# A change to a kernel

A Trainium2 kernel in raw Bass. Each change is traced through the code before it is run; then its result is given, and at the end why.

## The inputs

From the reference program:

~~~python
D_MODEL = 1024
BATCH = 1
SEQ = 512
DEPTH = 1
CHUNK = 64
Q_BLOCK = 128
HEAD_DIM = 64
H_DIFF = 4
H_FOX = 6
H_CHUNK = 6
N_PREV_CHUNKS = 8
REL_CLIP = 128
D_FF = 2816
CONV_WIDTH = 3
PLE_DIM = 256
EPS = 1e-6
NEG_INF = -1e30
W_DIFF = H_DIFF * HEAD_DIM
W_FOX = H_FOX * HEAD_DIM
W_CHUNK = H_CHUNK * HEAD_DIM
MIX_WIDTH = W_DIFF + W_FOX + W_CHUNK
IN_SIZES = (W_DIFF,) * 5 + (W_FOX,) * 3 + (H_FOX,) + (W_CHUNK,) * 3
IN_COLS = sum(IN_SIZES)
IN_SPLITS = tuple(int(c) for c in np.cumsum(IN_SIZES)[:-1])
ALIBI_SLOPES = tuple(2.0 ** (-8.0 * (h + 1) / H_DIFF) for h in range(H_DIFF))
SSD_EXPAND = 2
D_SSD = SSD_EXPAND * D_MODEL
SSD_HEADDIM = 64
SSD_HEADS = D_SSD // SSD_HEADDIM
SSD_GROUPS = 8
SSD_STATE = 128
SSD_CONV = 4
SSD_CHUNK = 128
D_XBC = D_SSD + 2 * SSD_GROUPS * SSD_STATE
POOL_WINDOWS = (2, 4, 8, 16)
POOL_GROUPS = len(POOL_WINDOWS)
D_POOL = D_MODEL
POOL_GDIM = D_POOL // POOL_GROUPS
N_BRANCHES = 2
N_EXPERTS = 64
TOP_K = 8
N_EXPERT_GROUPS = 8
def setup_inputs(seed=0):
    out = dict(first_inputs(seed))
    for name, value in second_inputs(seed + 1).items():
        if name != "x":
            out[name + "_2"] = value
    return out
def setup_inputs(seed=0):
    import zlib
    import numpy as np
    out = dict(_drawn_inputs(seed))
    spreads = {}
    factors = {'rel_bias': 3.892,
     'ln_ple': 3.96,
     'norm_mix_g_2': 6.093,
     'conv_b_2': 48.312,
     'D_skip_2': 64.0,
     'ssd_norm_g_2': 51.416,
     'pool_scale_2': 20.559,
     'final_norm_g_2': 7.783,
     'conv_b': 3.03,
     'norm_ffn_g_2': 8.0,
     'router_bias_2': 8.0}
    for name, (base, spread) in spreads.items():
        noise = np.random.default_rng([zlib.crc32(name.encode()), seed]).standard_normal(out[name].shape)
        drawn = base * np.exp(spread * noise) if base else spread * noise
        out[name] = __import__('jax').numpy.asarray(drawn.astype(out[name].dtype))
    for name, factor in factors.items():
        out[name] = (out[name] * factor).astype(out[name].dtype)
    return out
~~~

## The kernel

This version passes the check below. Parts that the changes do not touch are left out, as marked.

~~~python
import math
from contextlib import ExitStack
import concourse.bass as bass
from concourse import mybir
P = 128
T = 512
D = 1024
KD = D // P
TT = T // P
HD = 64
N_DIFF, N_FOX, N_CHUNK = 4, 6, 6
HEADS = N_DIFF + N_FOX + N_CHUNK
FF = 2816
FT = FF // P
# ... lines 15 to 48 left out
RING = NSLOT * PANEL
# ... lines 50 to 56 left out
def two_blocks(nc, A, out_T, u_rows, y_rows):
# ... lines 58 to 63 left out
    with ctx:
# ... lines 65 to 67 left out
        def S(name):
            if name not in sems:
                sems[name] = ctx.enter_context(nc.semaphore(name))
            return sems[name]
# ... lines 72 to 82 left out
        small = sb("small", [P, 192])
# ... lines 84 to 113 left out
        ROW_SUM = small[:, 88:168]
        RECIP = small[:, 168:172]
# ... lines 116 to 118 left out
        NORM_INV = RECIP
# ... lines 120 to 123 left out
        att = lay(RING, qk=(20, T), V=(TT, D), tab_diff=(N_DIFF, T), tab_chunk=(N_CHUNK, T),
                  F8=(T,), t=(6, T), pt2=(TT, T))
        TABLES = RING + 20 * T + TT * D
        F8_AT = TABLES + (N_DIFF + N_CHUNK) * T
        fgt = lay(F8_AT - 2 * T, x=(T,), l=(T,))
        NORMED = inv
        def pt_slot(u):
            return sq[:, u % 8, :] if u % 8 < 4 else att["pt2"][:, u % 8 - 4, :]
# ... lines 132 to 195 left out
        PLAN_COLS, _ = places([(name, 1) for name in ("lane", "pos", "free", "pairs", "minus", "half", "back", "expert", "last",
# ... lines 197 to 204 left out
        PLAN = {name: first for name, (first, _) in PLAN_ROWS.items()}
# ... lines 206 to 221 left out
        N_QK = 20
        PRODUCTS, _ = places([("z", N_QK + 5 * TT + 1), ("wo", KD), ("up", 2 * FT), ("down", 12), ("ple", 2 * KD),
                              ("x", 9), ("pool", KD), ("ssd", 6 * SG), ("gates", 16), ("ssd_out", 4),
                              ("pool_out", KD), ("wo2", KD), ("router", 1)])
        PRODUCTS = {name: first for name, (first, _) in PRODUCTS.items()}
# ... lines 227 to 252 left out
        Z_PANELS = [(0, 256), (256, 512), (512, 768), (768, 1024), (1024, 1280), (1280, 1536), (1536, 1792),
# ... lines 254 to 269 left out
        for kind, *_ in Z_GROUPS:
# ... lines 271 to 341 left out
        for i, (copies, _, _) in enumerate(PANELS):
            counted[SLOT_OF[i]] += 16 * len(copies)
            ARRIVED.append(counted[SLOT_OF[i]])
        W_UNITS, _ = places([("z", len(Z_PANELS)), ("wo", 4), ("up", FT), ("down", 12), ("ple", 4), ("in2", len(IN2_UNITS)),
                             ("pool_out", 4), ("wo2", 4)])
        W_UNITS = {name: first for name, (first, _) in W_UNITS.items()}
        W_LOW, _ = places([("z", len(Z_PANELS)), ("wo", 4), ("up", FT), ("down", 12), ("ple", 4), ("in2", len(IN2_TILES)),
                           ("pool_out", 4), ("wo2", 4)])
        W_LOW = {name: first for name, (first, _) in W_LOW.items()}
        def in2_part(u, of):
            n, width, _ = IN2_UNITS[u]
# ... lines 353 to 398 left out
        UNITS, MAPS, SCORED = [], [], []
        for v in range(STEPS):
            pair, qt = divmod(v, TT)
            if pair < N_DIFF // 2:
                maps = [(pair, 4 + pair), (2 + pair, 6 + pair)]
            elif pair < (N_DIFF + N_FOX) // 2:
                maps = [(6 + pair, 9 + pair)]
            else:
                maps = [(9 + pair, 12 + pair)]
            n = len(maps)
            for half in range(2):
                UNITS.append((2 * pair + half, qt, len(MAPS), n))
                SCORED += [len(MAPS) - n * half + 2 * j + half + 1 for j in range(n)]
                MAPS += maps
        UNIT_OF = [u for u, (_, _, _, n) in enumerate(UNITS) for _ in range(n)]
        def table(hh, qt):
            if hh < N_DIFF:
                whole = att["tab_diff"][:, hh, :]
            elif hh < N_DIFF + N_FOX:
                whole = const("causal")
            else:
                whole = att["tab_chunk"][:, hh - N_DIFF - N_FOX, :]
            return whole[:, T - P * (qt + 1):T]
        block = ctx.enter_context(nc.Block())
        @block.sync
        def _(sp):
            for i, (copies, _, _) in enumerate(PANELS):
                for j in BEFORE[i]:
                    if j >= 0:
                        sp.wait_ge(PANELS[j][1], PANELS[j][2])
                for dst, src in copies:
                    sp.dma_start(dst, src).then_inc(S(f"panel_in_slot{SLOT_OF[i]}"), 16)
            sp.wait_ge(S("mixed"), 3 * KD)
            sp.dma_start(moe["sgu"][:, :, 0:FE], A["ws_gate"].rearrange("(k p) n -> p k n", p=P)).then_inc(S("shared_in"), 16)
            sp.dma_start(moe["sgu"][:, :, FE:2 * FE], A["ws_up"].rearrange("(k p) n -> p k n", p=P)).then_inc(S("shared_in"), 16)
            sp.dma_start(moe["sdn"], A["ws_down"].rearrange("(k p) n -> p k n", p=P)).then_inc(S("shared_in"), 16)
            def load_run(m, first=False):
                e = sp.value_load(plan[0:1, bass.ds(m + PLAN["expert"], 1)], min_val=0, max_val=E - 1)
                lane = sp.value_load(plan[0:1, bass.ds(m + PLAN["lane"], 1)], min_val=0, max_val=3)
                free = sp.value_load(plan[0:1, bass.ds(m + PLAN["free"], 1)], min_val=1, max_val=MAX_BLOCKS)
                for name, through, k, dst in (("we_gate", "up_through", KD, moe["gu"][:, :, 0:KD * FE]),
                                              ("we_up", "up_through", KD, moe["gu"][:, :, KD * FE:2 * KD * FE]),
                                              ("we_down", "down_through", 2, moe["dn"])):
                    if not first:
                        sp.wait_ge(S(f"{name}_in"), m * 16)
                    sp.wait_ge(S(through), free)
                    sp.nop(nofuse=True)
                    sp.dma_start(dst[:, bass.ds(lane, 1), :].rearrange("p a f -> p (a f)"),
                                 A[name][bass.ds(e, 1)].rearrange("a (p k) n -> p (a k n)", k=k))\
                      .then_inc(S(f"{name}_in"), 16)
            sp.wait_ge(S("u_stored"), 16 * TT)
            for p in range(2):
                sp.wait_ge(S(f"y_added{p}"), 16)
            sp.wait_ge(S("second_zeroed"), 16 * (TT + 1))
            sp.wait_ge(S("plan_known"), 1)
            runs = sp.value_load(plan[0:1, PLAN["runs"]:PLAN["runs"] + 1], min_val=2, max_val=MAX_HALVES)
            pairs_but_one = sp.value_load(plan[0:1, PLAN["pairs"]:PLAN["pairs"] + 1], min_val=TT * TOP // 2 - 1,
                                            max_val=MAX_BLOCKS // 2 - 1)
            pairs = pairs_but_one + 1
            load_run(0, True)
            with sp.Fori(1, runs) as m:
                load_run(m)
            for p in range(2):
                sp.wait_ge(S(f"y_added{p}"), pairs * 16 + 16)
            for tt in range(TT):
                for n in range(2):
                    sp.dma_start(acc[n][:, tt, :], y_rows[n * Y_ROWS + tt * P:n * Y_ROWS + (tt + 1) * P, :])\
                      .then_inc(S(f"panel_in_slot{tt}"), 16)
            for tt in range(TT):
                for half in range(2):
                    sp.wait_ge(S("norm_out"), KD * NORM_OUT["n6"] + KD * tt + 4 * half + 4)
                    sp.dma_start(out_T[4 * half * P:4 * (half + 1) * P, tt * P:(tt + 1) * P].rearrange("(k p) n -> p k n", p=P),
                                 hn[:, 4 * half:4 * half + 4, tt * P:(tt + 1) * P]).then_inc(S("stored"), 16)
            sp.wait_ge(S("stored"), 16 * 2 * TT)
        @block.gpsimd
        def _(pool_eng):
            pool_eng.dma_start(cols[:, :], A["cols"]).then_inc(S("cols_in"), 16)
            for k in range(4):
                pool_eng.dma_start(h[:, 2 * k:2 * k + 2, :],
                                   A["x_T"][2 * k * P:(2 * k + 2) * P, :].rearrange("(k p) n -> p k n", p=P))\
                        .then_inc(S(f"x_in{k}"), 16)
                if k == 0:
                    pool_eng.dma_start(shp[:, :], A["shape_consts"]).then_inc(S("shp_in"), 16)
            for pn in range(len(Z_PANELS)):
                pool_eng.wait_ge(S("w_high"), pn + 1)
                pool_eng.tensor_tensor(z_weights(pn, "low"), z_weights(pn, "whole"), z_weights(pn, "high").bitcast(f32),
                                       ALU.subtract).then_inc(S("w_low"), 1)
            pool_eng.wait_ge(S("product"), PRODUCTS["z"] + len(Z_GROUPS))
# ... lines 487 to 492 stand in the diff
                    pool_eng.tensor_tensor(square_weights(name, u, "low"), square_weights(name, u, "whole"),
                                           square_weights(name, u, "high").bitcast(f32), ALU.subtract)\
                            .then_inc(S("w_low"), 1)
            low_weights("wo")
            for pair in range(FT):
                w = up_columns(pair, slot(up_panels[pair // 2], 512))
                pool_eng.wait_ge(S("w_high"), W_UNITS["up"] + pair + 1)
                pool_eng.tensor_tensor(up_low(pair), w, up_high(pair).bitcast(f32), ALU.subtract)\
                        .then_inc(S("w_low"), 1)
            for j in range(len(DOWN_UNITS)):
                pool_eng.wait_ge(S("w_high"), W_UNITS["down"] + j + 1)
                pool_eng.tensor_tensor(unit_weights(j, "low"), unit_weights(j, "whole"),
                                       unit_weights(j, "high").bitcast(f32), ALU.subtract).then_inc(S("w_low"), 1)
            pool_eng.wait_ge(S("product"), PRODUCTS["down"] + 12)
            pool_eng.dma_start(ple["pT"], A["p_T"].rearrange("(k p) n -> p k n", p=P)).then_inc(S("p_in"), 16)
            low_weights("ple")
            pool_eng.wait_ge(S("product"), PRODUCTS["ple"] + 2 * KD)
            pool_eng.memset(pool["x"][:, :, 0:PAD], 0.0).then_inc(S("pads"), 1)
            pool_eng.memset(pool["s"][:, :, 0:PAD], 0.0).then_inc(S("pads"), 1)
            for j, (u, i) in enumerate(IN2_TILES):
                pool_eng.wait_ge(S("w_high"), W_UNITS["in2"] + u + 1)
                pool_eng.tensor_tensor(in2_tile(j, "low"), in2_tile(j, "whole"), in2_tile(j, "high").bitcast(f32),
                                       ALU.subtract).then_inc(S("w_low"), 1)
            for k in range(KD):
                pool_eng.wait_ge(S("pooled_high"), k + 1)
                pool_eng.tensor_tensor(pooled_low[:, k, :], mix["pooled"][:, k, :], pooled_high_tile(k).bitcast(f32),
                                       ALU.subtract).then_inc(S("pooled_low"), 1)
            low_weights("pool_out")
            low_weights("wo2")
            pool_eng.wait_ge(S("product"), PRODUCTS["router"] + 1)
            pool_eng.memset(moe["zero"], 0.0).then_inc(S("zero_set"), 1)
            pool_eng.wait_ge(S("zero_set"), 1)
            for p in range(2):
                pool_eng.dma_start(y_rows[T + HD * p:T + HD * (p + 1), :], moe["zero"][0:HD, :])\
                        .then_inc(S(f"y_added{p}"), 16)
            for tt in range(TT + 1):
                pool_eng.dma_start(y_rows[Y_ROWS + tt * P:Y_ROWS + (tt + 1) * P, :], moe["zero"])\
                        .then_inc(S("second_zeroed"), 16)
            for tt in range(TT):
                pool_eng.wait_ge(S("sh_up"), tt + 1)
                if tt >= 2:
                    pool_eng.wait_ge(S("sh_ht"), tt - 1)
                pool_eng.tensor_tensor(moe["shid"][:, tt % 2, :], moe["ssg"][:, tt % 2, :], moe["sup"][:, tt % 2, :],
                                       ALU.mult).then_inc(S("sh_hid"), 1)
            def gather(b, p):
                pool_eng.tensor_copy(rows_in[p][:, :], moe["idx"][:, bass.ds(b, 1)]).then_inc(S("rows_known"), 1)
                pool_eng.wait_ge(S("rows_known"), b + 1)
                pool_eng.nop(nofuse=True)
                pool_eng.indirect_dma_start(moe["X"][:, p, :], None, u_rows[0:T, :], bass.IndirectOffsetOnAxis(rows_in[p][:, :], 0),
                                            bounds_check=T - 1, oob_is_err=False).then_inc(S(f"x_gathered{p}"), 16)
            def scatter(b, p, added):
                pool_eng.tensor_copy(rows_out[p][:, :], moe["out"][:, bass.ds(b, 1)]).then_inc(S("rows_back"), 1)
                pool_eng.wait_ge(S("rows_back"), b + 1)
                pool_eng.wait_ge(S("y_copied"), b * 2 + (2 * TT + 2))
                pool_eng.wait_ge(S(f"y_added{1 - p}"), added * 16)
                pool_eng.nop(nofuse=True)
                pool_eng.indirect_dma_start(y_rows, bass.IndirectOffsetOnAxis(rows_out[p][:, :], 0), moe["y"][:, p, :], None,
                                            compute_op=ALU.add).then_inc(S(f"y_added{p}"), 16)
            def weights(b, p):
                pool_eng.tensor_copy(moe["wcol"][:, p:p + 1], moe["ws"][:, bass.ds(b, 1)]).then_inc(S("w_known"), 1)
            pool_eng.wait_ge(S("blocks_known"), 3)
            pairs_but_one = pool_eng.value_load(plan[0:1, PLAN["pairs"]:PLAN["pairs"] + 1], min_val=TT * TOP // 2 - 1,
                                                max_val=MAX_BLOCKS // 2 - 1)
            pairs = pairs_but_one + 1
            pool_eng.wait_ge(S("u_stored"), 16 * TT)
            pool_eng.wait_ge(S("sh_gu"), TT)
            for p in range(2):
                gather(p, p)
                weights(p, p)
            for p in range(2):
                pool_eng.wait_ge(S("moe_tr"), 2 * p + 2)
                gather(2 + p, p)
            for p in range(2):
                pool_eng.wait_ge(S(f"shared_stored{p}"), 16 * TT // 2)
            pool_eng.wait_ge(S("second_zeroed"), 16 * (TT + 1))
            scatter(0, 0, 1)
            weights(2, 0)
            with pool_eng.Fori(2, pairs) as i:
                pool_eng.wait_ge(S("moe_tr"), i * 4 + (-2))
                gather(i * 2, 0)
# ... lines 573 to 583 left out
        def _(pe):
# ... lines 585 to 623 left out
            def norm_sums(name, parts):
                for n, k in enumerate(parts):
                    if k == "sum":
                        pe.wait_ge(S("norm_added"), 5 * NORMS[name])
                        squares = SQ_SUM
                    else:
                        pe.wait_ge(S("norm_sq"), KD * NORMS[name] + k + 1)
                        squares = sq[:, k % 4, :]
                    for tt in range(TT):
                        ins = nc.tensor.matmul(banks[NORM][:, tt:tt + 1], squares[:, tt * P:(tt + 1) * P],
                                               const("ones_d")[:, 0:1], start=n == tt == 0,
                                               stop=n == len(parts) - 1 and tt == TT - 1)
                    ins.then_inc(S("norm_sum"), 1)
            def norm_spread(name):
                pe.wait_ge(S("norm_inv"), NORMS[name] + 1)
                for tt in range(TT):
                    ins = nc.tensor.matmul(banks[NORM][:, tt * P:(tt + 1) * P], NORM_INV[:, tt:tt + 1].to_broadcast([P, P]),
                                           ident, start=True, stop=True)
                ins.then_inc(S("norm_spread"), 1)
            def normed(name, k):
                pe.wait_ge(S("norm_out"), KD * NORM_OUT[name] + k + 1)
            pe.wait_ge(S("shp_in"), 16)
            norm_sums("n1", range(KD))
            norm_spread("n1")
            j = 0
            pending = None
            def head_sum(j):
                pe.wait_ge(S("qk_sq"), j + 1)
                if j >= 2:
                    pe.wait_ge(S("qk_root"), j - 1)
                nc.tensor.matmul(banks[6 + j % 2][:, :], const("ones_h"), sq[:, j % 4, :], start=True,
                                 stop=True).then_inc(S("qk_sum"), 1)
            for t, (kind, pn, c, width) in enumerate(Z_GROUPS):
                pe.wait_ge(S("w_low"), pn + 1)
                if t >= 6:
                    pe.wait_ge(*Z_FREED[t - 6])
                high, low = z_weights(pn, "high"), z_weights(pn, "low")
                bank = banks[t % 6]
                if kind == "v":
                    now = slice(c * P, (c + 1) * P)
                    ins = split_product(bank[:, 0:width], lambda k: z_x_high[:, k, now], lambda k: x_low[:, k, now],
                                        lambda k: high[:, k, 0:width], lambda k: low[:, k, 0:width])
                else:
                    ins = staged_product(t, lambda n: (banks[n % 6][0:width, :],
                                                       lambda k: high[:, k, c + (n - t) * P:c + (n - t) * P + width],
                                                       lambda k: low[:, k, c + (n - t) * P:c + (n - t) * P + width]),
                                         lambda k: z_x_high[:, k, :], lambda k: x_low[:, k, :], 0)
                ins.then_inc(S("product"), 1)
                if pending is not None:
                    head_sum(pending)
                    pending = None
                if kind == "qk":
                    pending, j = j, j + 1
            if pending is not None:
                head_sum(pending)
            pe.wait_ge(S("qk_done"), N_QK)
            pe.wait_ge(S("v_done"), len(Z_GROUPS) - N_QK)
            pe.wait_ge(S("F_done"), 2)
            def scores(v):
                for j in range(UNITS[2 * v][3]):
                    for half in range(2):
                        hh, qt, first, n = UNITS[2 * v + half]
                        m = first + j
                        W = P * (qt + 1)
                        r = HD * half
                        fox = N_DIFF <= hh < N_DIFF + N_FOX
                        if m >= 4:
                            pe.wait_ge(S("t_done"), m - 3)
                        out = banks[m % 4][:, 0:W]
                        qi, ki = MAPS[m]
                        ins = nc.tensor.matmul(out, att["qk"][r:r + HD, qi, P * qt:P * qt + P],
                                               att["qk"][r:r + HD, ki, 0:W], start=True, stop=not fox)
                        if not fox:
                            ins.then_inc(S("s_scores"), 1)
                if fox:
                    for half in range(2):
                        hh, qt, m, _ = UNITS[2 * v + half]
                        r, f = HD * half, hh - N_DIFF
                        nc.tensor.matmul(banks[m % 4][:, 0:W], ident[r:r + N_FOX, r + f:r + f + 1].to_broadcast([N_FOX, P]),
                                         att["F8"][r:r + N_FOX, 0:W], start=False, stop=True).then_inc(S("s_scores"), 1)
# ... lines 704 to 710 stand in the diff
                    ins = nc.tensor.transpose(banks[4 + u % 2][:, kt * P:(kt + 1) * P], probs[:, kt * P:(kt + 1) * P], ident)
                ins.then_inc(S("tr_ready"), 1)
            def values(v):
                pair, qt = divmod(v, TT)
                pe.wait_ge(S("pt_done"), 2 * v + 2)
                if qt == 0 and pair >= 2:
                    pe.wait_ge(S("o_done"), pair - 1)
                for kt in range(qt + 1):
                    for half in range(2):
                        hh = 2 * pair + half
                        ins = nc.tensor.matmul(banks[6 + pair % 2][HD * half:HD * half + HD, qt * P:(qt + 1) * P],
                                               att["V"][:, kt, HD * hh:HD * hh + HD],
                                               pt_slot(2 * v + half)[:, kt * P:(kt + 1) * P], start=kt == 0, stop=kt == qt)
                ins.then_inc(S("o_ready"), 1)
            for v in range(STEPS + 3):
                if v < STEPS:
                    scores(v)
                if v >= 3:
                    values(v - 3)
                if 2 <= v < STEPS + 2:
                    transposes(2 * (v - 2))
                    transposes(2 * (v - 2) + 1)
            for i in range(2):
                pe.wait_ge(S("qk_sq"), N_QK + i + 1)
                nc.tensor.matmul(banks[i][:, :], const("ones_h"), sq[:, i, :], start=True,
                                 stop=True).then_inc(S("qk_sum"), 1)
            pe.wait_ge(S("o_done"), HEADS // 2)
            pe.wait_ge(S("qk_done"), N_QK + 2)
            for t in range(KD):
                pe.wait_ge(S("w_low"), W_LOW["wo"] + t // 2 + 1)
                if t >= 7:
                    pe.wait_ge(S("h_done"), t - 6)
                staged_product(t, square_tile("wo", lambda n: n % 7), lambda k: wo_x_high[:, k, :], lambda k: x_low[:, k, :],
                               KD, lambda k: (k - 2) % KD).then_inc(S("product"), 1)
            norm_sums("n2", ("sum", 6, 7))
            norm_spread("n2")
            def ada_columns(m):
                pe.wait_ge(S("ada_sum"), KD * (m + 1))
                for i in range(4):
                    ins = nc.tensor.matmul(banks[NORM][:, 4 * m + i:4 * m + i + 1],
                                           ffn["ada"][:, m % 2, P * i:P * i + P], ones[:, 0:1], start=True, stop=True)
                ins.then_inc(S("ada_columns"), 1)
            for i in range(2 * FT):
                pair = i // 2
                pe.wait_ge(S("w_low"), W_LOW["up"] + pair + 1)
                if i >= 6:
                    pe.wait_ge(S("taps"), 2 * (i - 5))
                high, low = up_high(pair), up_low(pair)
                staged_product(i, lambda n: (banks[n % 6][:, :], lambda k: high[:, k, n % 2, :], lambda k: low[:, k, n % 2, :]),
                               lambda k: x_high[:, k, :], lambda k: x_low[:, k, :], 2 * KD).then_inc(S("product"), 1)
                if i % 4 == 1 and i > 8:
                    ada_columns(i // 4 - 2)
            ada_columns(FT // 2 - 2)
            for j, (pn, k0, k1, t0) in enumerate(DOWN_UNITS):
                pe.wait_ge(S("w_low"), W_LOW["down"] + j + 1)
                for t in (t0, t0 + 1):
                    if t == 7 and k0 == 0:
                        pe.wait_ge(S("h_done"), KD + 1)
                    if j == 0:
                        w = [unit_weights(0, of)[:, :, P * t:P * t + P] for of in ("high", "low")]
                        high_pass(banks[t][:, :], lambda k: w[0][:, k, :], lambda k: w[1][:, k, :], hidden_high,
                                  (lambda k: pe.wait_ge(S("hid_high"), k + 1)) if t == 0 else None)
                        continue
                    for k in range(k0, k1):
                        if t == 0:
                            pe.wait_ge(S("hid_low"), k + 1)
                        w_high_k, w_low_k = (unit_weights(j, of)[:, k - k0, P * (t - t0):P * (t - t0) + P]
                                             for of in ("high", "low"))
                        for n, (w, x) in enumerate(((w_high_k, hidden_high(k)), (w_high_k, hid_low[:, k, :]),
                                                    (w_low_k, hidden_high(k)))):
                            ins = nc.tensor.matmul(banks[t % 7][:, :], w, x, start=k == 0 and n == 0,
                                                   stop=k == FT - 1 and n == 2)
                if j == 0:
                    for t in (0, 1):
                        for k in range(KD):
                            pe.wait_ge(S("hid_low"), k + 1)
                            ins = nc.tensor.matmul(banks[t][:, :], unit_weights(0, "high")[:, k, P * t:P * t + P],
                                                   hid_low[:, k, :], start=False, stop=False)
                ins.then_inc(S("product"), 1)
                if j in (4, 5):
# ... lines 791 to 1005 left out
                nc.tensor.matmul(banks[3][:, 0:TT * E], const("before"), sel, start=True, stop=False)
# ... lines 1007 to 1137 left out
            def last_spread(tt):
                pe.wait_ge(S("norm_inv"), NORMS["n6"] + tt + 1)
                nc.tensor.matmul(banks[6 + tt % 2][:, 0:P], RECIP[:, tt:tt + 1].to_broadcast([P, P]), ident, start=True,
# ... lines 1141 to 1149 left out
        def _(act):
# ... lines 1151 to 1197 left out
            for t, (kind, pn, c, width) in enumerate(Z_GROUPS):
# ... lines 1199 to 1210 left out
                if kind == "v":
                    v0 = V_PANELS[pn][0]
                    nc.scalar.activation(att["V"][:, c, v0:v0 + width], bank[:, 0:width], ACT.Copy)\
# ... lines 1214 to 1226 left out
            def exponentials(u):
                hh, qt, first, n = UNITS[u]
                for m in range(first, first + n):
                    act.wait_ge(S("t_done"), m + 1)
                    buf = att["t"][:, m % 6, 0:P * (qt + 1)]
                    nc.scalar.activation(buf, buf, ACT.Exp, bias=NEG_MAX[:, m:m + 1], scale=-1.0,
                                         accum_out=ROW_SUM[:, m:m + 1]).then_inc(S("e_done"), 1)
            def transposed(u):
                W = P * (UNITS[u][1] + 1)
# ... lines 1236 to 1292 left out
            for p in range(FT):
                for part in range(2):
                    i = 2 * p + part
# ... lines 1296 to 1298 left out
                    ch = FT * part + p
# ... lines 1300 to 1551 left out
            for tt in range(TT):
# ... lines 1553 to 1560 left out
                nc.scalar.activation(RECIP[:, tt:tt + 1], banks[4 + tt % 2][:, 0:1], ACT.Sqrt, bias=EPS_COLUMN)\
                  .then_inc(S("norm_root"), 1)
        @block.vector
        def _(dve):
# ... lines 1565 to 1574 left out
            def apply_norm(name, gain, done):
                dve.wait_ge(S("norm_root"), NORMS[name] + 1)
                nc.vector.reciprocal(NORM_INV, NORM_INV).then_inc(S("norm_inv"), 1)
                dve.wait_ge(S("norm_spread"), NORMS[name] + 1)
                for k in range(KD):
                    nc.vector.scalar_tensor_tensor(hn[:, k, :], h[:, k, :], gain(k), banks[NORM][:, :], ALU.mult,
                                                   ALU.mult).then_inc(S("norm_" + done), 1)
            def low_parts(high, first):
                for k in range(KD):
                    dve.wait_ge(S("x_high"), first + k + 1)
                    nc.vector.tensor_tensor(x_low[:, k, :], hn[:, k, :], high[:, k, :].bitcast(f32), ALU.subtract)\
                      .then_inc(S("x_low"), 1)
            def add_squares(name, k):
                dve.wait_ge(S("norm_sq"), KD * NORMS[name] + k + 1)
                if k > 1:
                    dve.wait_ge(S("norm_added"), squares_in(name, k - 1))
                nc.vector.tensor_tensor(SQ_SUM, sq[:, 0, :] if k == 1 else SQ_SUM, sq[:, k % 4, :], ALU.add)\
                  .then_inc(S("norm_added"), 1)
            dve.wait_ge(S("cols_in"), 16)
            nc.vector.tensor_scalar(col("conv_w2", 0, 5 * 32), col("conv_w2", 0, 5 * 32), 0.5, None, ALU.mult)\
              .then_inc(S("prepared"), 1)
            for i in range(2):
                nc.vector.tensor_tensor_reduce(out=inv[:, 1, 64 * i:64 * i + 64], in0=col("lam", 128 * i, 64),
                                               in1=col("lam", 128 * i + 64, 64), scale=1.0, scalar=0.0,
                                               op0=ALU.mult, op1=ALU.add, accum_out=LAM_DOT[:, i:i + 1])\
                  .then_inc(S("prepared"), 1)
            nc.vector.tensor_scalar(SUBLN, col("subln"), 1.0 - LAM_INIT, None, ALU.mult).then_inc(S("prepared"), 1)
            apply_norm("n1", lambda k: col("ln_mix", k), "out")
            low_parts(z_x_high, 0)
            dve.wait_ge(S("act_made"), ACT_MADE["lam_exp"])
            nc.vector.tensor_scalar(NEG_LAM, LAM_EXP[:, 1:2], LAM_EXP[:, 0:1], LAM_INIT, ALU.subtract,
                                    ALU.subtract).then_inc(S("prepared"), 1)
            j = 0
            for t, (kind, *_) in enumerate(Z_GROUPS):
                if kind == "qk":
                    dve.wait_ge(S("qk_root"), j + 1)
                    nc.vector.reciprocal(inv[:, j % 2, :], inv[:, j % 2, :]).then_inc(S("qk_inv"), 1)
                    dve.wait_ge(S("qk_inv"), j + 1)
                    nc.vector.scalar_tensor_tensor(att["qk"][:, j, :], banks[t % 6][:, :],
                                                   col("qk_gain", QK_GAIN[j]), inv[:, j % 2, :], ALU.mult,
                                                   ALU.mult).then_inc(S("qk_done"), 1)
                    j += 1
                if kind == "fg":
                    dve.wait_ge(S("act_made"), ACT_MADE["fg_ln"])
                    x, l = fgt["x"][0:N_FOX, :], fgt["l"][0:N_FOX, :]
                    step(nc.vector.scalar_tensor_tensor(x, x, 0.0, l, ALU.min, ALU.subtract))
                    step(nc.vector.tensor_tensor_scan(l, ones[0:N_FOX, 0:1].to_broadcast([N_FOX, T]), x, 0.0, ALU.mult,
                                                      ALU.add))
                    for half in range(2):
                        nc.vector.tensor_scalar(att["F8"][HD * half:HD * half + N_FOX, :], l, -8.0, None, ALU.mult)\
                          .then_inc(S("F_done"), 1)
            dve.wait_ge(S("shp_in"), 16)
            dve.wait_ge(S("product"), PRODUCTS["z"] + len(Z_GROUPS))
            for i in range(N_DIFF):
                nc.vector.tensor_scalar(att["tab_diff"][:, i, :], const("dist"), 8.0 * 2.0 ** (-2.0 * (i + 1)), None,
                                        ALU.mult).then_inc(S("prepared"), 1)
            dve.wait_ge(S("prepared"), PREPARED["tables"] + N_DIFF)
            def chunk_tables():
                dve.wait_ge(S("rel_in"), 16 * N_CHUNK)
                for f in range(N_CHUNK):
                    tab = att["tab_chunk"][:, f, :]
                    nc.vector.scalar_tensor_tensor(tab, tab, 8.0, const("chunked"), ALU.mult, ALU.add)\
                      .then_inc(S("prepared"), 1)
                dve.wait_ge(S("prepared"), PREPARED["tables"] + N_DIFF + N_CHUNK)
            def logits(u):
                hh, qt, first, n = UNITS[u]
                W = P * (qt + 1)
                if hh == N_DIFF and qt == 0:
                    chunk_tables()
                for m in range(first, first + n):
                    dve.wait_ge(S("s_scores"), SCORED[m])
                    if m >= 6:
                        dve.wait_ge(S("probs_done" if UNITS[UNIT_OF[m - 6]][3] == 2 else "tr_ready"), UNIT_OF[m - 6] + 1)
                    nc.vector.tensor_tensor_reduce(out=att["t"][:, m % 6, 0:W], in0=banks[m % 4][:, 0:W],
                                                   in1=table(hh, qt), scale=-0.125, scalar=3.0e38, op0=ALU.add,
                                                   op1=ALU.min, accum_out=NEG_MAX[:, m:m + 1])\
                      .then_inc(S("t_done"), 1)
            def probabilities(u):
                hh, qt, m, n = UNITS[u]
                W = P * (qt + 1)
                r = RECIP[:, 2 * (u % 2):2 * (u % 2) + n]
# ... lines 1656 to 1661 stand in the diff
                    return
                if u >= 2:
                    dve.wait_ge(S("tr_ready"), u - 1)
                step(nc.vector.tensor_scalar(r[:, 1:2], r[:, 1:2], NEG_LAM, None, ALU.mult))
                step(nc.vector.tensor_scalar(out, part, r[:, 0:1], None, ALU.mult))
                nc.vector.scalar_tensor_tensor(out, att["t"][:, (m + 1) % 6, 0:W], r[:, 1:2], out, ALU.mult,
                                               ALU.add).then_inc(S("probs_done"), 1)
            dve.wait_ge(S("prepared"), PREPARED["neg_lam"] + 1)
            for u in range(len(UNITS) + 2):
                if u < len(UNITS):
                    logits(u)
                if u >= 2:
                    probabilities(u - 2)
            dve.wait_ge(S("prepared"), PREPARED["subln"] + 1)
            for i in range(2):
                dve.wait_ge(S("qk_root"), N_QK + i + 1)
                nc.vector.reciprocal(inv[:, i, :], inv[:, i, :]).then_inc(S("qk_inv"), 1)
                dve.wait_ge(S("qk_inv"), N_QK + i + 1)
                nc.vector.scalar_tensor_tensor(hn[:, i, :], hn[:, i, :], SUBLN, inv[:, i, :], ALU.mult, ALU.mult)\
                  .then_inc(S("qk_done"), 1)
            for n in range(KD):
                k = (n + 2) % KD
                dve.wait_ge(S("x_high"), KD + n + 1)
                nc.vector.tensor_tensor(x_low[:, k, :], hn[:, k, :], wo_x_high[:, k, :].bitcast(f32), ALU.subtract)\
                  .then_inc(S("x_low"), 1)
            for t in range(KD):
                if 2 <= t < 7:
                    add_squares("n2", t - 1)
                dve.wait_ge(S("product"), PRODUCTS["wo"] + t + 1)
                nc.vector.tensor_tensor(h[:, t, :], h[:, t, :], banks[t % 7][:, :], ALU.add).then_inc(S("h_done"), 1)
            apply_norm("n2", lambda k: col("ln_ffn", k), "out")
            low_parts(x_high, 2 * KD)
            def ada_rows(m):
                panel_here(dve, ada_panels[m])
                if m >= 2:
                    dve.wait_ge(S("ada_columns"), m - 1)
                w = slot(ada_panels[m], 512)
                out = ffn["ada"][:, m % 2, :]
                for k in range(KD):
                    if k == 0:
                        ins = nc.vector.tensor_scalar(out, w[:, k, :], C_ACT[:, 0:1], None, ALU.mult)
                    else:
                        ins = nc.vector.scalar_tensor_tensor(out, w[:, k, :], C_ACT[:, k:k + 1], out, ALU.mult,
                                                             ALU.add)
                    ins.then_inc(S("ada_sum"), 1)
                    dve.wait_ge(S("ada_sum"), KD * m + k + 1)
            dve.wait_ge(S("act_made"), ACT_MADE["c_act"])
            for i in range(2 * FT):
                p, part = divmod(i, 2)
                ch = FT * part + p
                cv, u = ffn["cv"][:, i % 6, :], banks[i % 6]
                dve.wait_ge(S("tap2"), i + 1)
                for back in (1, 2):
                    nc.vector.scalar_tensor_tensor(cv[:, back:T], u[:, 0:T - back],
                                                   col("conv_w", (2 - back) * 2 * FT + ch), cv[:, back:T],
                                                   ALU.mult, ALU.add).then_inc(S("taps"), 1)
                    dve.wait_ge(S("taps"), 2 * i + back)
                if part == 1:
                    dve.wait_ge(S("sg_done"), p + 1)
                    nc.vector.tensor_tensor(ffn["hid"][:, p, :], ffn["sg"][:, p % 2, :], cv, ALU.mult)\
                      .then_inc(S("hid_done"), 1)
                if i % 4 == 0 and i >= 4:
                    ada_rows(i // 4 - 1)
            for k in range(FT):
                dve.wait_ge(S("hid_high"), k + 1)
                nc.vector.tensor_tensor(hid_low[:, k, :], ffn["hid"][:, k, :], hidden_high(k).bitcast(f32),
                                        ALU.subtract).then_inc(S("hid_low"), 1)
            for m in (FT // 2 - 1, FT // 2):
                ada_rows(m)
            for half in range(2):
                for t in range(4 * half, 4 * half + 4):
                    if t in (4, 6):
                        for k in {4: (1, 2, 3), 6: (4, 5)}[t]:
                            add_squares("n3", k)
                    dve.wait_ge(S("product"), PRODUCTS["down"] + 6 * half + 5 + t % 4 // 2)
                    nc.vector.tensor_tensor(h[:, t, :], h[:, t, :], banks[t % 7][:, :], ALU.add)\
                      .then_inc(S("h_done"), 1)
                if half == 0:
                    dve.wait_ge(S("ada_columns"), 2 * N_ADA)
                    nc.vector.tensor_tensor(mod[:, :], banks[NORM][:, 0:N_ADA * KD], col("b_ada", 0, N_ADA * KD),
# ... lines 1742 to 1901 left out
            for g in range(SG):
                dve.wait_ge(S("y_root"), g + 1)
                nc.vector.reciprocal(Y_INV[:, g % 2, :], Y_INV[:, g % 2, :]).then_inc(S("y_inv"), 1)
# ... lines 1905 to 1986 left out
            step(nc.vector.reciprocal(moe["wsum"], moe["wsum"]))
# ... lines 1988 to 2109 left out
            def last_inverse(tt):
                dve.wait_ge(S("norm_root"), NORMS["n6"] + tt + 1)
                nc.vector.reciprocal(RECIP[:, tt:tt + 1], RECIP[:, tt:tt + 1]).then_inc(S("norm_inv"), 1)
# ... lines 2113 to 2126 left out
def shape_constants(np):
# ... lines 2128 to 2149 left out
    return np.concatenate([parts[name] for name, _ in SHAPE_SIZES], axis=1).astype(np.float32)
def kernel(**inputs):
# ... lines 2152 to 2179 left out
    arrays = {
        "cols": np.concatenate([columns[name] for name, _ in COLUMN_SIZES], axis=1),
# ... lines 2182 to 2203 left out
~~~

## The check

Each version is built for the chip and then run in the instruction-level simulator with its race detector on. The run must end, and the outputs must be finite and agree with the reference within bounds. A version can fail by a data race, a semaphore race, a deadlock, NaN or inf, wrong values, a read of memory that it has not written, or a refusal by the build. The simulator fills memory that was never written with NaN and refuses most reads of bytes that still belong to an earlier tile.

## Change 1, to the kernel above

~~~diff
--- before.py
+++ after.py
@@ -487,6 +487,12 @@
             pool_eng.wait_ge(S("F_done"), 2)
             for f in range(N_CHUNK):
                 pool_eng.dma_start(att["tab_chunk"][:, f, :], A["rel_rows"][f]).then_inc(S("rel_in"), 16)
+            for u in range(4 * N_DIFF + 1, len(UNITS), 2):
+                hh, qt, m, _ = UNITS[u]
+                part = att["t"][:, m % 6, 0:P * (qt + 1)]
+                pool_eng.wait_ge(S("odd_inverse"), (u - 4 * N_DIFF) // 2 + 1)
+                pool_eng.tensor_scalar(part, part, RECIP[:, 2 * (u % 2):2 * (u % 2) + 1], None, ALU.mult)\
+                        .then_inc(S("odd_probs"), 1)
             def low_weights(name):
                 for u in range(4):
                     pool_eng.wait_ge(S("w_high"), W_UNITS[name] + u + 1)
@@ -704,7 +710,10 @@
             def transposes(u):
                 hh, qt, m, n = UNITS[u]
                 probs = NORMED[:, u % 2, :] if n == 2 else att["t"][:, m % 6, :]
-                pe.wait_ge(S("probs_done"), u + 1)
+                if n == 2:
+                    pe.wait_ge(S("probs_done"), u + 1)
+                else:
+                    pe.wait_ge(S("odd_probs" if u % 2 else "probs_done"), (u - 4 * N_DIFF) // 2 + 1 + (1 - u % 2) * 4 * N_DIFF)
                 if u >= 2:
                     pe.wait_ge(S("pt_done"), u - 1)
                 for kt in range(qt + 1):
@@ -1656,6 +1665,13 @@
                 out = NORMED[:, u % 2, 0:W]
                 part = att["t"][:, m % 6, 0:W]
                 dve.wait_ge(S("e_done"), m + n)
+                if n == 1 and u % 2 == 1:
+                    if u > 4 * N_DIFF + 1:
+                        dve.wait_ge(S("odd_probs"), (u - 4 * N_DIFF) // 2)
+                    nc.vector.reciprocal(r, ROW_SUM[:, m:m + n]).then_inc(S("odd_inverse"), 1)
+                    return
+                if n == 1:
+                    dve.wait_ge(S("probs_done"), 4 * N_DIFF + (u - 4 * N_DIFF) // 2)
                 step(nc.vector.reciprocal(r, ROW_SUM[:, m:m + n]))
                 if n == 1:
                     nc.vector.tensor_scalar(part, part, r, None, ALU.mult).then_inc(S("probs_done"), 1)
~~~

### Trace

1. Hunks in order.
- Hunk 1 (GpSimd): after the `rel_in` DMAs, a loop over odd units 17..63 multiplies `att["t"][:, m % 6, ...]` in place by one column of `RECIP`. It waits on `odd_inverse` and increments `odd_probs`. It stands before `low_weights("wo")`.
- Hunk 2 (TensorE): `transposes` waits on `probs_done` for n == 2, on `odd_probs` for odd single-map units, and on `probs_done` with a new count for even ones.
- Hunk 3 (VectorE): odd single-map units do only the reciprocal, increment `odd_inverse` and return. Even single-map units gain a wait on `probs_done`.

2. Unit numbering. STEPS is 8 pairs by 4 = 32, going by `values` and the loops (its definition is left out), so there are 64 units. Pairs 0 and 1 are n = 2, giving units 0..15 = 4*N_DIFF with maps m = 2u. Units 16..63 have n = 1 and m = u + 16. Unit 17 has m = 33, unit 63 has m = 79. The `ROW_SUM` width is 80, so m = 79 fits.

3. Counts for `odd_inverse`. GpSimd waits `(u - 16)//2 + 1`: u = 17 gives 1, u = 19 gives 2, u = 41 gives 13, u = 63 gives 24. VectorE increments once per odd unit, 24 in all, in the same order. Each wait is met by exactly its own unit's reciprocal.

4. Counts for `odd_probs`. TensorE waits, for odd u, `(u - 16)//2 + 1 + 0`: 1, 2, ..., 24. VectorE before odd u > 17 waits `(u - 16)//2`: u = 19 gives 1, u = 63 gives 23. That is the previous odd unit's multiply. Twenty-four increments are supplied, so no count exceeds the supply.

5. Counts for `probs_done`. Units 0..15 supply 16. Even unit 16 makes 17, 18 makes 18, and 62 makes 40. TensorE for even u waits `(u - 16)//2 + 1 + 16`: 17, 18, ..., 40. VectorE's new wait is `16 + (u - 16)//2`: u = 16 gives 16, u = 18 gives 17, u = 62 gives 39. These are its own earlier increments, already issued, so there is no self-lock. Does another printed wait still expect the old total of 64? In `logits`, `"probs_done" if UNITS[UNIT_OF[m - 6]][3] == 2 else "tr_ready"` uses `probs_done` only for units up to 15, so at most 16. Waits inside the omitted ACT lines and `BEFORE` cannot be read.

6. `RECIP` columns. Odd units use column 2, even single-map units column 0: different bytes, so a VectorE reciprocal for an even unit does not touch what GpSimd reads. Column 2 is rewritten for unit 19 only after `odd_probs` >= 1, which closes the write-after-read. Who last used column 2 before unit 17? Unit 15, whose r is columns 2 and 3. Unit 16 runs first on VectorE and waits `probs_done` >= 16, which unit 15's final instruction supplies, so unit 17's reciprocal cannot overtake it. Column 0 from unit 14 is covered by the same wait.

7. Is the first read of `RECIP` on GpSimd of written, landed data? The increment rides on `nc.vector.reciprocal(...)` itself, and the Trainium skill (PSUM page) says an engine-attached update fires on completion. So it is visible.

8. The bytes of `part`. ACT writes them in `exponentials`, incrementing `e_done`. VectorE waits `e_done` >= m + n before the odd reciprocal, so GpSimd is ordered after the exponential through VectorE. For unit 17 that is `e_done` >= 34, which covers map 33. TensorE reads the result after `odd_probs`. Reuse of the slot: map 39 (unit 23) goes to slot 3 again, and `logits(23)` waits `tr_ready` >= 18, meaning the transposes of unit 17 are complete, which itself followed `odd_probs` 1. So overwriting is ordered after both the GpSimd write and the TensorE read.

9. Do two GpSimd multiplies conflict? Units 17 and 19 use slots 33 % 6 = 3 and 35 % 6 = 5. The GPSIMD page warns that cores do not wait for each other between Pool instructions. Each core works on its own 16 partitions here, and unit 19 also waits `odd_inverse` 2, which stands behind `odd_probs` 1. The two are therefore ordered.

10. Semaphore order. `odd_probs` increments are chained: multiply k+1 needs reciprocal k+1, which waited for multiply k. `odd_inverse` increments are chained the same way. For `probs_done`, consecutive even increments used to be separated by odd ones; the new even wait makes 18 follow 17 in completion. No wait can be met by a different increment.

11. Legality. `tensor_scalar` on GpSimd has SBUF source, SBUF destination and a [P, 1] SBUF scalar from `small`; no PSUM operand. The neighbours run `tensor_tensor` with elementwise ALU ops on the same engine. The Trainium skill does not list a ban on a pointer scalar there. Widths 128..512 match what VectorE wrote before. The transposed operand is the same tile under the same name.

12. Deadlock through GpSimd queue order. The multiplies now sit before `low_weights("wo")`. GpSimd's 17th-unit wait needs `probabilities(17)`, issued in VectorE iteration 19. VectorE before that needs `chunk_tables()` at u = 16, which waits `rel_in`; those DMAs are issued above the loop. So no cycle there.

13. The steady-state cycle. Take v = 15 on TensorE: `scores(15)` covers units 30 and 31, with m = 46 and 47, waiting `t_done` up to 44, i.e. map 43, unit 27. `logits(27)` waits `tr_ready` >= 22, unit 21. That was transposed in TensorE iteration 12, earlier in its queue. Unit 21 needs multiply 3, which needs its reciprocal in VectorE iteration 23, before `logits(27)`. All dependencies point backwards. At the end, unit 63 is processed in VectorE iteration 65 and transposed in TensorE iteration 33, after `scores` has ended.

14. What does the delay to `low_weights("wo")` block? TensorE waits `W_LOW["wo"]` only after `o_done`, at the end of attention. SP panel loads may be held, yet no printed attention wait needs a later panel. Whether ACT waits on `w_low` between exponentials lies in lines 1236 to 1292, left out, so nothing is claimed of it.

15. After attention, `RECIP` is `NORM_INV` for n2. The last multiply precedes `tr_ready` 64, the copies, `values`, `o_done` and the `wo` products, from which the n2 sums come. The column is free by then. VectorE's later writes to `inv` do not touch `att["t"]`.

16. Weighing. No printed line gives a fault. The riskiest access is GpSimd reading `RECIP` column 2 while VectorE moves on; `dve.wait_ge(S("odd_probs"), (u - 4 * N_DIFF) // 2)` closes it, with unit 16's `probs_done` wait closing the first trip. The remaining risk is a hidden wait on the lowered `probs_done` total or on an early `w_low`. The forecast is a pass.

Verdict before the run: it passes the check (chance of passing: 85 in 100).

### Result

The version passed the check. It also gave the right result on a Trainium2 chip.

## Why change 1 passed

A near version failed with a data race:

~~~text
RaceCondition: Single-core race (core 0)
WRITE(small) without proper synchronization with prior op READ(small) which is DVE instruction #214, but this WRITE is only synchronized with DVE instructions through #213.
Prior Instruction I-11743 : DVE TensorScalarPtr wait:S[vector_step]>=51 out=[dt.float32@arena_set+33280:[[37928, 128], [1, 128]]] in=[dt.float32@arena_set+33280:[[37928, 128], [1, 128]], dt.float32@small_set+168:[[192, 128], [1, 1]]] op0=AluOpType.mult reverse0=False op1=AluOpType.bypass reverse1=False apply_transpose=False is_tensor_scalar_addr=False is_scalar_tensor_tensor=False is_tensor_tensor_scan=False negate_second_output=False  update:S[probs_done]++1
[cut]
~~~

From that version to this one:

~~~diff
--- before.py
+++ after.py
@@ -1671,4 +1671,6 @@
                     nc.vector.reciprocal(r, ROW_SUM[:, m:m + n]).then_inc(S("odd_inverse"), 1)
                     return
+                if n == 1:
+                    dve.wait_ge(S("probs_done"), 4 * N_DIFF + (u - 4 * N_DIFF) // 2)
                 step(nc.vector.reciprocal(r, ROW_SUM[:, m:m + n]))
                 if n == 1:
~~~

The weak place is `RECIP` column 0. Every even single-map unit writes it with `step(nc.vector.reciprocal(r, ...))` and reads it with the multiply that increments `probs_done`. Two units later the next even reciprocal overwrites it.

In the passing kernel, the odd unit between also ran its reciprocal through `step`. VectorE's wait on that later instruction covered the earlier multiply. Change 1 makes odd units increment `odd_inverse` and return, so VectorE no longer waits there. The `odd_probs` wait reaches only the preceding odd unit, which comes before the even multiply.

The new wait restores the order: unit 18 waits `probs_done` >= 17, unit 16's multiply, and unit 62 waits 39, unit 60's.

The near version lacks exactly that wait. Its message names the prior read, I-11743: width 128, scalar at column 168 of `small`, `RECIP` column 0, updating `probs_done`. Its `vector_step` of 51 fits unit 16 (2 forget-gate steps, 48 from sixteen two-map units, 1 reciprocal). The unsynchronised write is likely unit 18's reciprocal; that instruction is cut.

The rule comes from the message: issue order on VectorE does not count as synchronisation. The Trainium skill's VectorE page likewise says the DRAIN is no data fence.

The trace in hindsight. The forecast was right, but the decisive hazard was not traced. Step 5 counted the new wait correctly (16, 17, ..., 39) yet used it only to exclude a self-lock, and step 10 only to order increments. Step 6 compared even with odd columns and closed unit 14's use of column 0, but not one even multiply against the next even reciprocal, which the near version's run shows to be the race. Step 16 ranked column 2 as riskiest.

Step 2 (`STEPS`), step 5 (`BEFORE`, ACT waits) and step 14 rested on left-out lines; step 11 on a missing ban. The pass and the chip run settle the pointer scalar on GpSimd and the feared hidden waits.

To carry over. When a change moves some units' work off VectorE, list which earlier reads their self-waits also ordered, and check each scratch column's next write against its last read on the same engine.
